# A change to a kernel

A Trainium2 kernel in Tile. Each change is traced through the code before it is run; then its result is given, and at the end why.

## The inputs

From the reference program:

~~~python
D_MODEL = 1024
BATCH = 1
SEQ = 512
DEPTH = 2
NORM_EPS = 1e-6
N_MOD = 6
Q_BLOCK = 128
NEG_INF = -1e30
SSD_HEADS = 16
SSD_HEAD_DIM = 64
SSD_INNER = SSD_HEADS * SSD_HEAD_DIM
SSD_STATE = 128
SSD_GROUPS = 2
SSD_CONV = 4
SSD_CONV_CH = SSD_INNER + 2 * SSD_GROUPS * SSD_STATE
SSD_CHUNK = 128
MLA_HEADS = 8
MLA_Q_RANK = 384
MLA_KV_RANK = 256
MLA_NOPE = 64
MLA_ROPE = 32
MLA_V = 64
ROPE_THETA = 10000.0
GLA_HEADS = 4
GLA_DK = 128
GLA_DV = 256
GLA_GATE_RANK = 16
GLA_GATE_NORM = 16.0
GLA_CHUNK = 64
NSA_HEADS = 8
NSA_GROUPS = 2
NSA_HEAD_DIM = 64
NSA_CMP_BLOCK = 32
NSA_CMP_STRIDE = 16
NSA_CMP_HIDDEN = 256
NSA_SEL_BLOCK = 64
NSA_N_SEL = 16
NSA_WINDOW = 512
NSA_FORCE = 1e4
FFN_HIDDEN = -(-8 * D_MODEL // (3 * 256)) * 256
L0_SIZES = (SSD_INNER, SSD_CONV_CH, SSD_HEADS, MLA_Q_RANK, MLA_KV_RANK, MLA_ROPE)
L0_IN = sum(L0_SIZES)
L0_CAT = SSD_INNER + MLA_HEADS * MLA_V
L1_IN = sum(L1_SIZES)
L1_CAT = GLA_HEADS * GLA_DV + NSA_HEADS * NSA_HEAD_DIM
DEPTH_2 = 1
def setup_inputs(seed=0):
    out = dict(first_inputs(seed))
    for name, value in second_inputs(seed + 1).items():
        if name != "x":
            out[name + "_2"] = value
    for name, value in third_inputs(seed + 2).items():
        if name != "x":
            out[name + "_3"] = value
    return out
def setup_inputs(seed=0):
    import zlib
    import numpy as np
    out = dict(_drawn_inputs(seed))
    spreads = {}
    factors = {'l0_q_a_norm_g': 3.103}
    for name, (base, spread) in spreads.items():
        noise = np.random.default_rng([zlib.crc32(name.encode()), seed]).standard_normal(out[name].shape)
        drawn = base * np.exp(spread * noise) if base else spread * noise
        out[name] = jnp.asarray(drawn.astype(out[name].dtype))
    for name, factor in factors.items():
        out[name] = (out[name] * factor).astype(out[name].dtype)
    return out
~~~

## The kernel

This version passes the check below. Parts that the changes do not touch are left out, as marked.

~~~python
import collections
from contextlib import ExitStack, contextmanager, nullcontext
import numpy as np
import concourse.bass as bass
import concourse.tile as tile
from concourse import mybir
from concourse._compat import with_exitstack
F32 = mybir.dt.float32
F32R = mybir.dt.float32r
I32 = mybir.dt.int32
U32 = mybir.dt.uint32
AF = mybir.ActivationFunctionType
# ... lines 13 to 20 left out
HALVES = (slice(0, T // 2), slice(T // 2, T))
# ... lines 22 to 36 left out
L0_SLOTS = dict(s4=18, xd=2, xdd=1, st=2)
# ... lines 38 to 41 left out
class Core:
    def __init__(self, ctx, tc, a, offs):
# ... lines 44 to 46 left out
        self.cpool, self.wpool, self.tpool, self.hpool = pool("cpool"), pool("wpool"), pool("tpool"), pool("hpool")
# ... lines 48 to 56 left out
        self.mark, self.st, self.pace = None, "a", None
    def load_consts(self, group, queue=None):
        self.consts(group, self.cpool.tile([128, self.a[group].shape[1]], F32, name=group), queue)
        if group == "vec":
            self.vec = self.groups.pop(group)
        else:
            self.ident = self.c("ident")
# ... lines 64 to 68 left out
    def consts(self, group, t=None, queue=None):
        if t is None:
            t = self.s4([128, self.a[group].shape[1]])
# ... lines 72 to 83 left out
    def nm(self, s):
        self.n += 1
        return f"{s}_{self.n}"
    @contextmanager
    def psum(self, **banks):
        with self.tc.tile_pool(name=self.nm("ps"), bufs=1, space=PSUM) as self.xpool:
# ... lines 90 to 97 left out
    def stream(self, st):
        was, self.st = self.st, st
        yield
        self.st = was
    def tmp(self, shape=(128, T), dt=F32):
        return self.spool.tile(list(shape), dt, tag="t" + self.st, name=self.nm("t" + self.st), bufs=self.tmps[self.st])
    def small(self, shape, tag="sm", bufs=8):
        tag += self.st
        return (self.spool if bufs == 1 else self.tpool).tile(list(shape), F32, tag=tag, name=self.nm(tag), bufs=bufs)
    def ps(self, shape=(128, T), st=None):
        st = st or self.st
        st = "a" if st == "d" else st
        return self.xpool.tile(list(shape), F32, tag="p" + st, name=self.nm("p" + st), bufs=self.banks[st])
    def pg(self):
        return self.pp.tile([128, T], F32, tag="pg", name=self.nm("pg"), bufs=2)
    def s4(self, shape=(128, 2, T), dt=F32, tag="s4"):
        return self.spool.tile(list(shape), dt, tag=tag, name=self.nm(tag), bufs=self.nslots[tag] if isinstance(self.nslots, dict) else self.nslots)
    def fa(self, dt=F32, tag="s4"):
        tiles = {}
# ... lines 117 to 123 left out
    def h4(self, i, dt=F32):
        i %= 8
        t = self.hslots[i]
        if t is None or dt != F32R or t.dtype != F32R:
            self.hslots[i] = t = self.hpool.tile([128, 2, T], dt, tag=f"h{i}", name=self.nm("h"), bufs=1)
        return t
    def ha(self, slots, dt=F32):
        tiles = {}
# ... lines 132 to 148 left out
        at = self.tc.cur_priority
# ... lines 150 to 157 left out
        at = self.tc.cur_priority
# ... lines 159 to 164 left out
        at = self.tc.cur_priority
# ... lines 166 to 172 left out
    def wtiles(self, src, blocks):
        nc, n = self.nc, blocks * 128
        raw, hi, lo = (self.wpool.tile([128, 1024], dt, tag=t, name=self.nm(t), bufs=b)[:, :n] for t, dt, b in (("wraw", F32, WB[0]), ("whi", F32R, WB[1]), ("wlo", F32R, WB[1])))
        o = raw
        if len(src.shape) == 4:
            o, src = raw.rearrange("p (m k n) -> p m k n", m=src.shape[0], n=128), src.rearrange("m p k n -> p m k n")
        else:
            o = raw.rearrange("p (k n) -> p k n", k=src.shape[1])
# ... lines 181 to 184 left out
    def wload(self, w, m0, nm, k0, nk):
        out, per = [], max(1, 8 // nk)
        for m in range(0, nm, per):
            n = min(per, nm - m)
# ... lines 189 to 195 left out
        mm(ps, wh, xl, start=False, stop=False)
        self.mm_mark = mm(ps, wl, xh, start=False, stop=last)
        return i
    def gemm(self, w, x, evac, m0=0, nm=None, wide=0, tail=0):
        nm = w.shape[0] - m0 if nm is None else nm
        n = 0
        if wide:
            n = min(3 if getattr(x, "halved", False) else max(4, wide), nm)
            self.gemm_wide(w, x, evac, m0, n)
        for g in range(n, nm - tail, 2):
            self.gemm_group(w, x, evac, m0 + g, min(2, nm - tail - g))
        if tail:
            self.gemm_tail(w, x, evac, m0 + nm - tail, tail)
    def gemm_group(self, w, x, evac, m0, n):
        nk, at = w.shape[2], self.tc.cur_priority
        pss = [self.pg() for _ in range(n)]
# ... lines 212 to 219 left out
    def gemm_tail(self, w, x, evac, m0, n):
        nk = w.shape[2]
        ws = [self.wload(w, m0, n, k0, min(8, nk - k0)) for k0 in range(0, nk, 8)]
        hooks = {HOOK0: f for f in evac.chain}
        for half in HALVES:
            pss = [self.pg() if half.start == 0 or n == 1 else self.ps(st="a") for _ in range(n)]
# ... lines 226 to 238 left out
    def gemm_wide(self, w, x, evac, m0, n):
        nk = w.shape[2]
        pss = [self.pg() if i < 2 else self.ps(st="ab"[i > 3]) for i in range(n)]
        halves = HALVES if getattr(x, "halved", False) else [slice(0, T)]
# ... lines 243 to 267 left out
    def gemm_tok(self, w, x, evac, n0=0, n=None):
        nc = self.nc
        nk, at = w.shape[1], self.tc.cur_priority
        n = w.shape[2] if n is None else n
        pss = [self.pg() if j < 2 else self.ps(st="a") for j in range(4)]
# ... lines 273 to 290 left out
    def split(self, hi, lo, src, scale=None):
# ... lines 292 to 299 left out
    def sq_acc(self, acc, src, first, scale=1.0):
# ... lines 301 to 303 left out
        else:
            s = self.tmp()[:, : src.shape[-1]]
            nc.scalar.activation(s, src, AF.Square, scale=scale)
            nc.vector.tensor_add(acc, acc, s)
    def tok_sums(self, tiles, p=None, first=True, last=True):
# ... lines 309 to 313 left out
    def pow_rstd(self, p, n, eps, pool=False):
        nc = self.nc
        w = p.shape[-1]
# ... lines 317 to 323 left out
        for _ in range(3):
# ... lines 325 to 328 left out
    def rstd_tok(self, tiles, n, eps=EPS, pool=False):
# ... lines 330 to 334 left out
    def bcast_to(self, p, r, j0):
        for j in range(j0, j0 + r.shape[-1]):
            self.nc.tensor.matmul(p[:, j * 128 : j * 128 + 128], r[:, j - j0 : j - j0 + 1].to_broadcast([128, 128]), self.ident, start=True, stop=True)
    def rstd(self, tiles, n, eps=EPS, pool=False):
# ... lines 339 to 348 left out
    def norm_h(self, r, x, gain, shift=None, update=None, h=None, half=slice(0, T)):
# ... lines 350 to 352 left out
        for k in range(KD):
# ... lines 354 to 364 left out
            else:
                self.mark = nc.scalar.activation(hi, t, AF.Identity, bias=shift(k))
                nc.vector.scalar_tensor_tensor(lo, t, shift(k), hi.bitcast(F32), ALU.add, ALU.subtract)
        return h
    def set_rows(self, h):
        if getattr(h, "rtok", None) is not None:
            h.rows = self.spool.tile([128, T], F32, name=self.nm("rows"))
# ... lines 372 to 377 left out
        held = {}
# ... lines 379 to 393 left out
        evac, after = end()
# ... lines 395 to 399 left out
def _cols(w, idx):
    idx = np.asarray(idx)
    assert len(idx) % 128 == 0
    k = w.shape[0] // 128
# ... lines 404 to 407 left out
def _all(w):
    return _cols(w, np.arange(w.shape[1]))
def _tok(w):
    return _f(w.reshape(-1, 128, w.shape[1]).transpose(1, 0, 2))
def _pv(a):
    return a.reshape(-1, 128).T
def _rows(a, at, n=128):
    out = np.zeros((n, a.shape[1] if a.ndim > 1 else 1), a.dtype)
    out[at : at + a.shape[0]] = a.reshape(a.shape[0], -1)
    return out
def _taps(w):
    t, c = w.shape
# ... lines 420 to 431 left out
WEIGHTS = {
    "xT": lambda i: _f(i["x"][0].T.reshape(8, 128, 512).transpose(1, 0, 2)),
    "pos": lambda i: _f(i["positions"]),
# ... lines 435 to 563 left out
CST = {
    "ident": _grid(lambda p, u: p == u, 128),
    "ones": _grid(lambda p, u: p >= 0, 1),
    "rows": _grid(lambda p, u: u // 4 == u % 4, 16),
    "mhalf": _grid(lambda p, u: np.full(p.shape, -0.5), 1),
# ... lines 569 to 606 left out
def _offsets(parts):
    out, at = {}, 0
    for name, a in parts.items():
        out[name] = (at, a.shape[1])
        at += a.shape[1]
# ... lines 612 to 621 left out
class Layer0:
    def l0_rope(self, tab):
        nc = self.nc
        pi = self.tmp(dt=I32)
        nc.scalar.dma_start(pi, self.a["pos"].partition_broadcast(128))
# ... lines 627 to 641 left out
    def conv_evac(self, out, ps, w, taps, bias=None):
        nc = self.nc
        if bias is None:
            nc.scalar.activation(out, ps, AF.Copy, scale=w(taps - 1))
        else:
            nc.scalar.activation(out, ps, AF.Identity, scale=w(taps - 1), bias=bias)
        for s in range(1, taps):
            nc.vector.scalar_tensor_tensor(out[:, s:], ps[:, : T - s], w(taps - 1 - s), out[:, s:], ALU.mult, ALU.add)
    def silu_half(self, out, u):
        nc = self.nc
        t = self.tmp()[:, : u.shape[-1]]
        nc.scalar.activation(t, u, AF.Tanh)
        nc.vector.scalar_tensor_tensor(out, t, 1.0, u, ALU.add, ALU.mult)
    def softplus(self, out, x, shape):
        nc = self.nc
        e = self.tmp(shape)
        nc.scalar.activation(e, x, AF.Abs)
        nc.scalar.activation(e, e, AF.Exp, scale=-1.0)
        nc.scalar.activation(e, e, AF.Ln, bias=1.0)
        nc.vector.scalar_tensor_tensor(out, x, 0.0, e, ALU.max, ALU.add)
    def scan128(self, out, x):
        for t in (slice(c, c + 128) for c in range(0, T, 128)):
            self.nc.vector.tensor_tensor_scan(out[:, t], self.c("rst128")[: x.shape[0]], x[:, t], 0.0, ALU.mult, ALU.add)
    def attn_scores(self, q, k, w, bias, l, m=None):
        nc = self.nc
        s = self.ps()
        nc.tensor.matmul(s[:, :w], q, k, start=True, stop=True)
        p = self.tmp()
        m = self.small([128, 1], tag="m") if m is None else m
        nc.vector.tensor_tensor_reduce(p[:, :w], s[:, :w], bias, -1.0, 3e38, ALU.add, ALU.min, m)
        nc.scalar.activation(p[:, :w], p[:, :w], AF.Exp, bias=m, scale=-1.0, accum_out=l)
        return p
    def attn_pv(self, o, p, w, v, even=True):
        nc = self.nc
        nb = w // 128
        pt = self.ps()
        for b in range(nb):
            nc.tensor.transpose(pt[:, b * 128 : b * 128 + 128], p[:, b * 128 : b * 128 + 128], self.ident)
        st = self.tmp()
        if even:
            nc.scalar.activation(st[:, :w], pt[:, :w], AF.Copy)
        else:
            nc.vector.tensor_copy(st[:, :w], pt[:, :w])
        for b in range(nb):
            nc.tensor.matmul(o, st[:, b * 128 : b * 128 + 128], v(b), start=b == 0, stop=b == nb - 1)
    def pipeline(self, units, steps=1):
        live = []
        for u in [*units, *[None] * steps]:
            live = [g for g in [u, *live] if g is not None and next(g, live) is not live]
        assert not live
# ... lines 692 to 694 left out
    def l0_body(self, h, end):
# ... lines 696 to 706 left out
        def ev_a(m, ps):
# ... lines 708 to 720 left out
            else:
                nc.scalar.activation(dtr, ps[:16], AF.Identity, bias=self.v("l0_dtb")[:16])
# ... lines 723 to 775 left out
        ev, after = end()
# ... lines 777 to 780 left out
    def l0_attention(self, qh, kh, vt):
        nc = self.nc
        po, l = {}, {}
        def unit(i, hd):
            w, blk = 128 * (i + 1), slice(i * 128, i * 128 + 128)
            if hd == 0:
                po[i], l[i] = self.ps(), self.small([128, 8], tag="l")
            p = self.attn_scores(qh(hd)[:, blk], kh(hd)[:, :w], w, self.c("cmask")[:, T - w :], l[i][:, hd : hd + 1])
            yield
            self.attn_pv(po[i][:, hd * 64 : hd * 64 + 64], p, w, lambda b: vt(b)[:, hd * 64 : hd * 64 + 64], hd % 2)
            if hd == 7:
                li, o = l.pop(i), po.pop(i)
                nc.vector.tensor_scalar(li, li, 1e-30, None, ALU.max)
                nc.vector.reciprocal(li, li)
                ot = self.tmp()
                nc.vector.tensor_mul(ot.rearrange("p (h d) -> p h d", d=64), o.rearrange("p (h d) -> p h d", d=64), li.unsqueeze(2).to_broadcast([128, 8, 64]))
                self.attn_out(qh, ot, blk)
        self.pipeline(unit(i, hd) for i in range(4) for hd in range(8))
    def attn_out(self, out, ot, blk):
        nc = self.nc
        p = self.ps()
        for j in range(4):
            nc.tensor.transpose(p[:, j * 128 : j * 128 + 128], ot[:, j * 128 : j * 128 + 128], self.ident)
# ... lines 804 to 806 left out
    def l0_ssd(self, xbc, zs, misc, cs, fill):
# ... lines 808 to 811 left out
        nc.scalar.activation(al, self.v("l0_alog")[:16], AF.Exp)
        nc.vector.tensor_scalar(adt, dt, al, -1.0, ALU.mult, ALU.mult)
        self.scan128(cs, adt)
        pt = self.ps()
        for c in range(4):
            nc.tensor.transpose(pt[:, c * 16 : c * 16 + 16], dt[:, c * 128 : c * 128 + 128], self.ident[:16, :16])
            nc.tensor.transpose(pt[:, 64 + c * 16 : 80 + c * 16], cs[:, c * 128 : c * 128 + 128], self.ident[:16, :16])
        dc = misc[:, 64:192]
        nc.vector.tensor_copy(dc, pt[:, :128])
        dtT, csT = (dc[:, i * 64 : i * 64 + 64].rearrange("p (c h) -> p c h", h=16) for i in range(2))
        pl = self.ps()
        nc.tensor.matmul(pl[:, :64], self.ident[:, 127:128].to_broadcast([128, 128]), dc[:, 64:], start=True, stop=True)
        ecl, dec = misc[:, 192:256], misc[:, 256:320]
        nc.scalar.activation(ecl, pl[:, :64], AF.Exp)
        nc.vector.tensor_sub(dec, pl[:, :64], dc[:, 64:])
        nc.scalar.activation(dec, dec, AF.Exp)
        ecl, dec = (x.rearrange("p (c h) -> p c h", h=16) for x in (ecl, dec))
        h8 = lambda ap: ap.rearrange("p (h d) -> p h d", d=64)
        by4 = lambda ap: ap.rearrange("p (h l) -> p h l", l=128)
        xds, xdds, bgs, sts = {}, {}, {}, {}
        def chunk(c):
            blk = slice(c * 128, c * 128 + 128)
            xd, bg = self.s4([128, 1024], tag="xd"), self.tmp()
            xds[c], bgs[c] = xd, bg
            p = self.ps()
            for g in range(2):
                nc.tensor.matmul(p[:, g * 128 : g * 128 + 128], xbc(8 + g)[:, blk], xbc(10 + g)[:, blk], start=True, stop=True)
                if c < 3:
                    nc.tensor.transpose(p[:, 256 + g * 128 : 384 + g * 128], xbc(8 + g)[:, blk], self.ident)
            nc.vector.tensor_mul(by4(bg[:, :256]), by4(p[:, :256]), self.c("tri").unsqueeze(1).to_broadcast([128, 2, 128]))
            if c < 3:
                nc.scalar.activation(bg[:, 256:], p[:, 256:], AF.Copy)
            for q in range(2):
                p = self.ps()
                for i in range(4):
                    self.pe_mark = nc.tensor.transpose(p[:, i * 128 : i * 128 + 128], xbc(q * 4 + i)[:, blk], self.ident)
                nc.vector.tensor_mul(h8(xd[:, q * 512 : q * 512 + 512]), h8(p), dtT[:, c, q * 8 : q * 8 + 8].unsqueeze(2).to_broadcast([128, 8, 64]))
            if c < 3:
                xdds[c] = self.s4([128, 1024], tag="xdd")
                nc.gpsimd.tensor_tensor(h8(xdds[c]), h8(xd), dec[:, c].unsqueeze(2).to_broadcast([128, 16, 64]), op=ALU.mult)
        def state(c):
            bg, xdd, new = bgs[c], xdds.pop(c), self.s4([128, 1024], tag="st")
            sts[c] = new
            if c:
                nc.gpsimd.tensor_tensor(h8(new), h8(sts[c - 1]), ecl[:, c].unsqueeze(2).to_broadcast([128, 16, 64]), op=ALU.mult)
            for g in range(2):
                gs = slice(g * 512, g * 512 + 512)
                p = self.ps()
                self.pe_mark = nc.tensor.matmul(p, bg[:, 256 + g * 128 : 384 + g * 128], xdd[:, gs], start=True, stop=True)
                if c == 0:
                    nc.scalar.activation(new[:, gs], p, AF.Copy)
                else:
                    nc.vector.tensor_add(new[:, gs], new[:, gs], p)
        def unit(c, b):
            blk, g = slice(c * 128, c * 128 + 128), b // 2
            if b == 0:
                fill(c)
                if c < 3:
                    state(c)
            if b == 2 and c < 3:
                chunk(c + 1)
            bc = self.ps()
            for i in range(4):
                hd = 4 * b + i
                nc.tensor.matmul(bc[:, i * 128 : i * 128 + 128], self.ident[:16, hd : hd + 1].to_broadcast([16, 128]), cs[:, blk], start=True, stop=True)
            e = self.tmp()
            nc.vector.tensor_sub(by4(e), by4(bc), csT[:, c, 4 * b : 4 * b + 4].unsqueeze(2).to_broadcast([128, 4, 128]))
            nc.vector.tensor_scalar(e, e, 0.0, None, ALU.min)
            nc.scalar.activation(e, e, AF.Exp)
            nc.vector.tensor_mul(by4(e), by4(e), bgs[c][:, g * 128 : g * 128 + 128].unsqueeze(1).to_broadcast([128, 4, 128]))
            if c:
                ce = self.tmp()
# ... lines 884 to 890 stand in the diff
                nc.tensor.matmul(o, xds[c][:, hd * 64 : hd * 64 + 64], e[:, i * 128 : i * 128 + 128], start=True, stop=c == 0)
                if c:
                    self.pe_mark = nc.tensor.matmul(o, sts[c - 1][:, hd * 64 : hd * 64 + 64], ce[:, i * 128 : i * 128 + 128], start=False, stop=True)
            for i in range(2):
                y = xbc(2 * b + i)[:, blk]
                nc.vector.scalar_tensor_tensor(y, y, self.v("l0_dskip", 2 * b + i), yp[:, i * 128 : i * 128 + 128], ALU.mult, ALU.add)
            if c == 3:
                nc.vector.tensor_tensor(xbc.pair(b), xbc.pair(b), zs.pair(b), op=ALU.mult)
        chunk(0)
        self.pipeline(unit(c, b) for c in range(4) for b in range(4))
class Layer1:
    def l1_mixer(self, h, end):
        with self.phase("l1", 22, L1_RES):
            return self.l1_body(h, end)
    def l1_body(self, h, end):
        nc, a = self.nc, self.a
        win = a["l1_in"]
        self.consts("cst1")
        gl = self.s4()
        glr, gk2 = gl[:64, 0], gl[:16, 1]
        nc.sync.dma_start(gk2, a["l1_gk2"])
        nq, kv, gqk, gg, bs = self.fa(), self.fa(), self.fa(), self.fa(), self.fa()
        def ev(m, ps):
            if m == 0:
                nc.scalar.activation(glr[:16], ps[:16], AF.Copy)
                nc.scalar.activation(glr[32:56], ps[32:56], AF.Tanh, scale=0.5)
            elif m < 5:
                nc.scalar.activation(nq(m - 1), ps, AF.Copy, scale=self.c("qscale")[:, m - 1 : m])
            elif m < 9:
                nc.vector.tensor_copy(kv(m - 5), ps)
            elif m < 13:
                nc.scalar.activation(gqk(m - 9), ps, AF.Copy, scale=128**-0.5)
            elif m < 17:
                nc.scalar.activation(gqk(m - 9), ps, AF.Copy)
            else:
                nc.scalar.activation(gg(m - 17), ps, AF.Copy, scale=0.5)
                self.silu_half(gg(m - 17), gg(m - 17))
        self.gemm(win, h, ev, 0, 9, wide=True)
        vt = self.s4([128, 4, 256])
        self.gemm_tok(a["l1_v"], self.tok(h), lambda j, ps: nc.vector.tensor_copy(vt[:, j], ps))
        with self.stream("b"):
            wins = [self.nsa_windows(kv(i)) for i in range(2)]
        self.gla_decays(bs, glr, gk2)
        prep = self.nsa_prep(glr, wins)
        for m in range(9, 17, 2):
            self.gemm(win, h, ev, m, 2)
            with self.stream("b"):
                nsa = next(prep)
        gv = [self.s4([128, 1024]) for _ in range(4)]
        for q in range(2):
            self.gemm_tok(a["l1_gv"], self.tok(h), lambda j, ps: nc.vector.tensor_copy(gv[j][:, q * 512 : q * 512 + 512], ps), q * 512, 512)
        self.gemm(win, h, ev, 17, 8)
        self.consts("cst1b")
        with self.stream("b"):
            self.nsa(nq, kv, vt, *nsa)
        self.gla(bs, gqk, gv, gg)
        om, yh = self.parts(), self.parts("h")
        for j in range(4):
            self.split(om.hi(j), om.lo(j), nq(j))
# ... lines 950 to 952 left out
        ev, after = end()
# ... lines 954 to 973 left out
    def l1_compress(self, r, w1, hs):
        nc = self.nc
        pss = self.ps()
        for k0 in (0, 8):
            for m in range(2):
                raw = self.wpool.tile([128, 8, 128], F32, tag="wraw", name=self.nm("wc"), bufs=WB[0])
# ... lines 980 to 988 left out
    def nsa_prep(self, glr, wins):
# ... lines 990 to 993 left out
        hk, hv = (misc[:, 384 + 0 : 512].rearrange("p (m n) -> p m n", m=2) for _ in range(2))
        nc.vector.tensor_scalar(glr[32:56], glr[32:56], 0.5, 0.5, ALU.mult, ALU.add)
        p = self.ps()
        for i in range(4):
            nc.tensor.transpose(p[:, i * 24 : i * 24 + 24], glr[32:56, i * 128 : i * 128 + 128], self.ident[32:56, 32:56])
# ... lines 999 to 1015 left out
        for q in range(4):
            r = slice(q * 32, q * 32 + 32)
            nc.vector.tensor_copy(vc[r, :, q * 64 : q * 64 + 64], p[r, :128].rearrange("p (g d) -> p g d", d=64))
        yield gt, kc, vc
    def nsa(self, nq, kv, vt, gt, kc, vc):
        nc = self.nc
        cd = self.c("cdist").rearrange("p (i n) -> p i n", n=32)
        ots, pos, ls = self.fa(), {}, {}
        def compressed(i):
            blk = slice(i * 128, i * 128 + 128)
            ps = [self.ps(), self.ps()]
            for j in range(4):
                for g in range(2):
                    r = slice(g * 64, g * 64 + 64)
# ... lines 1030 to 1038 left out
            nc.scalar.activation(sc, sc, AF.Exp)
            yield
            nc.vector.tensor_reduce(l, sc, axis=AX.X, op=ALU.add)
            pt = self.ps()
            for g in range(2):
                nc.tensor.transpose(pt[:, g * 128 : g * 128 + 128], sc[:, g * 4 : g * 4 + 4].rearrange("p h n -> p (h n)"), self.ident)
            st = self.tmp()
            nc.vector.tensor_copy(st[:, :256], pt[:, :256])
            po = self.ps()
            for g in range(2):
                nc.tensor.matmul(po[:, g * 256 : g * 256 + 256], st[:, g * 128 : g * 128 + 128], vc[:, g], start=True, stop=True)
            self.nsa_gate(ots(i), po, l, gt[:, i], 0, None)
        def full(i, b, j):
            w, blk = 128 * (i + 1), slice(i * 128, i * 128 + 128)
            if j == 0:
                ls[i, b] = self.small([128, 8], tag="l")
            s, p = [self.ps() for _ in range(2)], [self.tmp() for _ in range(2)]
            m, ms = self.small([128, 2], tag="m"), self.small([128, 2], tag="m")
            for g in range(2):
                r = slice(g * 64, g * 64 + 64)
                nc.tensor.matmul(s[g][:, :w], nq(j)[r, blk], kv(2 + b)[r, :w], start=True, stop=True)
            for g in range(2):
                nc.vector.tensor_tensor_reduce(p[g][:, :w], s[g][:, :w], self.c("ndist")[:, T - w :], -1.0, 3e38, ALU.add, ALU.min, m[:, g : g + 1])
            nc.vector.tensor_mul(ms, m, self.c("slope")[:, j::4])
            for g in range(2):
                h = 4 * g + j
                nc.scalar.activation(p[g][:, :w], p[g][:, :w], AF.Exp, bias=ms[:, g : g + 1], scale=-(2.0 ** -(h + 1)), accum_out=ls[i, b][:, h : h + 1])
            yield
            if j == 0:
                pos[i, b] = self.ps()
            for g in range(2):
                h = 4 * g + j
                self.attn_pv(pos[i, b][:, h * 64 : h * 64 + 64], p[g], w, lambda kb: vt[:, kb, b * 128 + g * 64 : b * 128 + g * 64 + 64], g)
            if j == 3:
                self.nsa_gate(ots(i), pos.pop((i, b)), ls.pop((i, b)), gt[:, i], 1 + b, ots(i))
# ... lines 1074 to 1078 left out
        self.pipeline(units)
# ... lines 1080 to 1088 left out
    def gla_decays(self, bs, glr, gk2):
        nc, es = self.nc, []
        for hd in range(4):
# ... lines 1092 to 1094 left out
            nc.scalar.activation(bs(hd), p, AF.Identity, bias=self.v("l1_bgk", hd))
            nc.scalar.activation(e, bs(hd), AF.Abs)
            last = nc.scalar.activation(e, e, AF.Exp, scale=-1.0)
            es.append(e)
        with self.tc.issue_after(last.ins):
            for e in es:
                nc.scalar.activation(e, e, AF.Ln, bias=1.0)
        for hd, e in enumerate(es):
            nc.vector.scalar_tensor_tensor(e, bs(hd), 0.0, e, ALU.min, ALU.subtract)
            self.scan128(bs(hd), e)
    def gla(self, bs, gqk, gv, gg):
# ... lines 1106 to 1111 left out
        def level(hd, lev):
            b, q, k = bs(hd), gqk(hd), gqk(4 + hd)
# ... lines 1114 to 1116 left out
            if lev < 7:
# ... lines 1118 to 1124 left out
                nc.scalar.activation(f, f, AF.Exp, scale=-S)
                for x, s in ((k, slice(0, hs)), (q, slice(hs, 2 * hs))):
# ... lines 1127 to 1129 left out
            pa = self.pg()
            if lev == 7:
                for c in range(4):
                    nc.tensor.matmul(ch(pa, c), ch(k, c), ch(q, c), start=True, stop=True)
                nc.vector.tensor_mul(at, c4(pa), self.ident.unsqueeze(1).to_broadcast([128, 4, 128]))
# ... lines 1135 to 1140 left out
        def across(hd):
            b, q, k = bs(hd), gqk(hd), gqk(4 + hd)
# ... lines 1143 to 1145 left out
            nc.scalar.activation(qe, b, AF.Exp, scale=S)
# ... lines 1147 to 1150 left out
            nc.scalar.activation(kd, kd, AF.Exp, scale=-S)
# ... lines 1152 to 1154 left out
            for c in range(3):
                nc.tensor.transpose(ch(pk, c), ch(kd, c), self.ident)
            nc.scalar.activation(kt[:, :384], pk[:, :384], AF.Copy)
            st = self.h4(3 * hd + 2).rearrange("p a t -> p (a t)")[:, :768].rearrange("p (c v) -> p c v", c=3)
            for c in range(3):
                p = self.ps()
                nc.tensor.matmul(p[:, :256], ch(kt, c), gv[c][:, hd * 256 : hd * 256 + 256], start=True, stop=True)
                if c == 0:
                    nc.scalar.activation(st[:, 0], p[:, :256], AF.Copy)
                else:
                    nc.vector.scalar_tensor_tensor(st[:, c], st[:, c - 1], eb[:, c : c + 1], p[:, :256], ALU.mult, ALU.add)
            yield
            sq = []
            for v in range(2):
                o = self.ps()
                for c in range(4):
                    nc.tensor.matmul(ch(o, c), gv[c][:, hd * 256 + v * 128 : hd * 256 + v * 128 + 128], ch(at, c), start=True, stop=c == 0)
                    if c:
                        nc.tensor.matmul(ch(o, c), st[:, c - 1, v * 128 : v * 128 + 128], ch(qe, c), start=False, stop=True)
# ... lines 1174 to 1183 left out
        for hd in range(4):
            units += [level(hd, lev) for lev in (7, *range(7))] + [across(hd)]
        self.pipeline(units, 2)
class Block2:
# ... lines 1188 to 1201 left out
    def b2_body(self, h, end):
# ... lines 1203 to 1205 left out
        ca, cc, held = self.fa(), self.fa(), {}
# ... lines 1207 to 1220 left out
        at = self.parts()
# ... lines 1222 to 1245 left out
        def ev_b(b, m, first=False):
            def f(_, ps):
# ... lines 1248 to 1255 left out
            self.gemm(a["b2_attn"], at, ev_b(0, m, True), m, 1)
            self.gemm(a["b2_sc"], sc, ev_b(1, m), m, 1)
        cf = self.parts()
        self.b2_conf_norm(cc, cf)
        for m in range(0, KD, 2):
            self.gemm(w, h, ev_g, 58 + m, 2)
            self.gemm(a["b2_conf"], cf, lambda i, ps: ev_b(i % 2, i)(i, ps), m, 2)
        mh = self.parts()
        for m in range(KD):
            nc.scalar.activation(mh.hi(m), mx(m), AF.Copy, scale=0.5)
            nc.vector.scalar_tensor_tensor(mh.lo(m), mx(m), 0.5, mh.hi(m).bitcast(F32), ALU.mult, ALU.subtract)
        ev, after = end()
        self.gemm(a["b2_o"], mh, ev, wide=True)
        with self.stream("b"):
            return after()
    def b2_conv(self, out, x, j):
        nc = self.nc
        tap = lambda i: self.v("b2_cw", j * 31 + i)
        nc.scalar.activation(out, x, AF.Identity, scale=tap(30), bias=self.v("b2_cb", j))
        for s in range(1, 31):
            nc.vector.scalar_tensor_tensor(out[:, s:], x[:, : T - s], tap(30 - s), out[:, s:], ALU.mult, ALU.add)
    def b2_conf_norm(self, cc, cf):
        nc = self.nc
        m = self.small([128, 8], tag="rs")[:, :4]
        nc.vector.tensor_scalar(m, self.tok_sums([cc(j) for j in range(6)]), 1.0 / 768, None, ALU.mult)
        mu, acc = self.bcast_tok(m), self.tmp()
        for j in range(6):
            nc.vector.tensor_sub(cc(j), cc(j), mu)
            self.sq_acc(acc, cc(j), j == 0)
        r = self.rstd([acc], 768)
        hg = self.small([128, 12], tag="hg", bufs=1)
        nc.vector.tensor_scalar(hg[:, :6], self.v("b2_lg"), 0.5, None, ALU.mult)
        nc.vector.tensor_scalar(hg[:, 6:], self.v("b2_lb"), 0.5, None, ALU.mult)
        for j in range(6):
            u = cc(j)
            nc.vector.tensor_mul(u, u, r)
            nc.scalar.activation(u, u, AF.Identity, scale=hg[:, j : j + 1], bias=hg[:, 6 + j : 7 + j])
            self.silu_half(u, u)
            self.split(cf.hi(j), cf.lo(j), u)
    def b2_attention(self, w, h, at):
        nc, a = self.nc, self.a
        ml = self.small([128, 2, 3, 4, 4], tag="ml", bufs=1)
        nm, ls = ml[:, 0], ml[:, 1]
        ob, qs, ks, vs, bs, pos = [], [], [], [], [], {}
        def project(g):
            q, k, v, bias = self.s4(), self.s4(), self.s4([128, 4, 256]), self.s4([128, 4, 256])
            for l, t in ((qs, q), (ks, k), (vs, v), (bs, bias)):
                l.append(t)
            def ev(m, ps):
                i = (m - 12) % 4
                o = (q, k)[i // 2][:, i % 2]
                if g:
                    o, ps = o.rearrange("p (r l) -> p r l", r=4), ps.rearrange("p (l r) -> p r l", r=4)
                nc.scalar.activation(o, ps, AF.Copy, scale=1.0 if i // 2 else 0.125)
            self.gemm(w, h, ev, 12 + 4 * g, 4)
            if g:
                nc.sync.dma_start(v, self.vd[g - 1].rearrange("(l r) n -> l r n", r=4))
            else:
                self.gemm_tok(a["b2_v"], self.tok(h), lambda j, ps: nc.scalar.activation(v[:, j], ps, AF.Copy), 0, 256)
# ... lines 1315 to 1358 stand in the diff
        nc = self.nc
        ml = [self.s4() for _ in range(3)]
        mt, lt = [t[:4, 0] for t in ml], [t[:4, 1] for t in ml]
        for src, dst in ((nm, mt), (ls, lt)):
            for g in range(3):
                p = self.ps()
                for j in range(4):
                    nc.tensor.transpose(p[:4, j * 128 : j * 128 + 128], src[:, g, j], self.ident)
                o, i = dst[g], p[:4]
                if g:
                    o, i = o.rearrange("p (l r) -> p r l", r=4), i.rearrange("p (r l) -> p r l", r=4)
                nc.vector.tensor_copy(o, i)
        mm = self.tmp([4, T])
        nc.vector.tensor_tensor(mm, mt[0], mt[1], op=ALU.min)
        nc.vector.tensor_tensor(mm, mm, mt[2], op=ALU.min)
        for g in range(3):
            nc.vector.tensor_sub(mt[g], mm, mt[g])
            nc.scalar.activation(mt[g], mt[g], AF.Exp)
            nc.vector.tensor_mul(lt[g], lt[g], mt[g])
        nc.vector.tensor_add(mm, lt[0], lt[1])
        nc.vector.tensor_add(mm, mm, lt[2])
        nc.vector.reciprocal(mm, mm)
        p = self.ps()
        for g in range(3):
            nc.vector.tensor_mul(mt[g], mt[g], mm)
            for j in range(4):
                i = g * 16 + j * 4
                nc.tensor.transpose(p[:, i : i + 4], self.b2_sub(mt[g], g, j), self.ident[:4, :4])
        cf = self.small([128, 48], tag="cf", bufs=1)
        nc.vector.tensor_copy(cf, p[:, :48])
        for g in range(3):
            o = ob[g].rearrange("p j (h d) -> p (j h) d", d=64)
            nc.vector.tensor_mul(o, o, cf[:, g * 16 : g * 16 + 16].unsqueeze(2).to_broadcast([128, 16, 64]))
        for f in range(2):
            p = self.ps()
            for g in range(3):
                for j in range(4):
                    nc.tensor.matmul(self.b2_sub(p, g, j), ob[g][:, j, f * 128 : f * 128 + 128], self.ident, start=g + j == 0, stop=g == 2, skip_group_check=True)
            self.split(at.hi(f), at.lo(f), p)
class Block3:
    def shift_evac(self, out, ps, i):
        nc = self.nc
        nc.scalar.activation(out, ps, AF.Copy, scale=self.omu[:, i : i + 1])
        nc.vector.scalar_tensor_tensor(out[:, 1:], ps[:, : T - 1], self.v("b3_mu", i), out[:, 1:], ALU.mult, ALU.add)
    def head_tok(self, src):
        nc = self.nc
        p = self.ps()
        for j in range(4):
            nc.tensor.matmul(p[:, 2 * j : 2 * j + 2], src[:, j * 128 : j * 128 + 128], self.c("hsel"), start=True, stop=True)
        return p[:, :8]
    def head_rstd(self, src, n, eps):
        return self.head_bcast(self.pow_rstd(self.head_tok(src), n, eps))
    def head_bcast(self, r):
        nc = self.nc
        e = self.tmp()
        nc.vector.tensor_copy(e.rearrange("p (a b) -> p a b", b=64), r.unsqueeze(2).to_broadcast([128, 8, 64]))
        p = self.ps()
        for j in range(4):
            sl = slice(j * 128, j * 128 + 128)
            nc.tensor.matmul(p[:, sl], e[:, sl], self.ident, start=True, stop=True)
# ... lines 1419 to 1428 left out
    def b3_body(self, h, end):
# ... lines 1430 to 1432 left out
        for g in ("cst3", "cst3b"):
            n = a[g].shape[1]
# ... lines 1435 to 1447 left out
        def ev_s(m, ps):
            if m == 0:
                nc.gpsimd.memset(ab, 0.0)
                nc.scalar.activation(ab[:4], ps[:4], AF.Identity, bias=self.v("b3_dtb")[:4])
# ... lines 1452 to 1464 left out
        ry, gq = self.fa(), [self.fa() for _ in range(3)]
# ... lines 1466 to 1517 left out
        ev, after = end()
# ... lines 1519 to 1521 left out
    def rwkv_in(self, w, h, j):
        x = self.fa(tag="s" + self.st)
# ... lines 1524 to 1528 left out
    def rwkv(self, x, j, lora, lt, gs, half, oka, ry):
        nc = self.nc
        kappa = float(np.exp(-0.5))
        H = [slice(0, 64), slice(64, 128)]
        st = "s" + self.st
        E = self.spool.tile([128, 8, 3, 64], F32, tag="rE", name=self.nm("rE"), bufs=2)
        pl, rk = self.small([128, 8], tag="pl", bufs=1), self.small([128, 8], tag="rk", bufs=1)
        r, k, v, s, al, kk, cs, e = (x(i) for i in range(8))
        cols = slice(128 * j, 128 * j + 128)
        p = self.ps()
        nc.tensor.matmul(p, lora[:64, 0, cols], lt[:64], start=True, stop=True)
        nc.scalar.activation(s, p, AF.Tanh, scale=0.5, bias=half[:, j : j + 1])
        nc.scalar.activation(s, s, AF.Identity, scale=0.5, bias=0.5)
        p = self.ps()
        nc.tensor.matmul(p, lora[64:, 0, cols], lt[64:], start=True, stop=True)
        nc.scalar.activation(al, p, AF.Tanh, scale=0.5, bias=half[:, 4 + j : 5 + j])
        sq = self.tmp()
        nc.scalar.activation(kk, k, AF.Copy, scale=self.v("b3_kk", j))
        nc.scalar.activation(sq, kk, AF.Square)
        nc.vector.tensor_mul(kk, kk, self.head_rstd(sq, 1, 1e-6))
        for c in range(8):
            t = slice(64 * c, 64 * c + 64)
            nc.vector.tensor_tensor_scan(cs[:, t], self.c("rst64"), s[:, t], 0.0, ALU.mult, ALU.add)
        nc.vector.tensor_sub(s, cs, s)
        nc.scalar.activation(s, s, AF.Exp, scale=-kappa)
        for o, y, z in zip(self.slots(E, lambda e: 1), self.halves(kk), self.halves(s)):
            nc.vector.tensor_mul(o, y, z)
        nc.scalar.activation(e, cs, AF.Exp, scale=-kappa)
# ... lines 1557 to 1559 left out
        nc.scalar.activation(e, cs, AF.Exp, scale=kappa)
        nc.vector.scalar_tensor_tensor(kk, al, 1.0, kk, ALU.add, ALU.mult)
        BK = self.s4([128, 8, 2, 64], tag=st)
        for o, y, z in zip(self.slots(BK, lambda e: e), self.halves(kk), self.halves(e)):
            nc.vector.scalar_tensor_tensor(o, y, -0.5, z, ALU.mult, ALU.mult)
        nc.scalar.activation(al, al, AF.Identity, scale=half[:, 8 + j : 9 + j], bias=oka[:, j : j + 1])
# ... lines 1566 to 1572 left out
        MM = [self.s4([128, 8, 128], tag=st) for _ in range(2)]
        for b in range(2):
            p = [self.ps() for _ in range(2)]
# ... lines 1576 to 1582 left out
        G, Z = (self.s4([128, 8, 128], tag=st) for _ in range(2))
        for dst, src in ((Z, lambda c: E[:, c, 1 - c % 2 : 3 - c % 2]), (G, lambda c: BK[:, c])):
            for b in range(2):
                p = self.ps()
                for q in range(4):
                    nc.tensor.transpose(p[:, q * 128 : q * 128 + 128], src(4 * b + q).rearrange("p s t -> p (s t)"), self.ident)
                nc.scalar.activation(dst[:, 4 * b : 4 * b + 4].rearrange("p c t -> p (c t)"), p, AF.Copy)
        sysc, outc = [slice(64, 128), slice(0, 64)], [slice(0, 64), slice(64, 128)]
        AB = lambda hp, c: MM[hp][H[c % 2], c, sysc[c % 2]]
        AK = lambda hp, c: MM[hp][H[1 - c % 2], c, sysc[c % 2]]
        XX = self.s4([128, 2, 8, 64], tag=st)
# ... lines 1594 to 1598 left out
        q32 = [slice(0, 32), slice(64, 96)]
# ... lines 1600 to 1623 left out
        for c in range(8):
# ... lines 1625 to 1628 left out
            else:
                nc.scalar.activation(Sl, S, AF.Copy, scale=pl[:, c : c + 1])
                pu = [self.ps() for _ in range(2)]
# ... lines 1632 to 1656 left out
        nc.scalar.activation(y, y, AF.Identity, scale=self.v("b3_lw", j), bias=self.v("b3_lb", j))
# ... lines 1658 to 1667 left out
    def invert(self, X, XT, LT, both):
        nc = self.nc
        H = [slice(0, 64), slice(64, 128)]
# ... lines 1671 to 1693 left out
        a, b = ([slice(64 * e + 32 * i, 64 * e + 32 * i + 32) for e in range(2)] for i in range(2))
        A, B = slice(0, 32), slice(32, 64)
# ... lines 1696 to 1721 left out
    def gdn_decays(self, ab):
# ... lines 1723 to 1726 left out
        nc.scalar.activation(al, self.v("b3_alog")[:4], AF.Exp)
# ... lines 1728 to 1730 left out
        for c in range(4):
            nc.tensor.transpose(p[:, c * 36 : c * 36 + 36], ab[:36, c * 128 : c * 128 + 128], self.ident[:36, :36])
# ... lines 1733 to 1736 left out
        nc.tensor.matmul(p[:, :144], self.ident[:, 127:128].to_broadcast([128, 128]), gb.rearrange("p c h -> p (c h)"), start=True, stop=True)
        gl = p[:, :144].rearrange("p (c h) -> p c h", h=36)[:, :, :4]
        sc = self.small([128, 4, 4, 4], tag="gsc", bufs=1)
        egl, kds, egc, nb = (sc[:, i] for i in range(4))
        nc.scalar.activation(egl, gl, AF.Exp)
        nc.vector.tensor_sub(kds, gl, gcT)
        nc.scalar.activation(kds, kds, AF.Exp)
        nc.scalar.activation(egc, gcT, AF.Exp)
        nc.vector.tensor_scalar(nb, beta, -1.0, None, ALU.mult)
        return gcT, beta, egl, kds, egc, nb
    def gdn(self, heads, gq, dec, ab, gz):
        nc = self.nc
        gcT, beta, egl, kds, egc, nb = dec
        H = [slice(0, 64), slice(64, 128)]
        by = lambda x: x.rearrange("p (c t) -> p c t", t=128)
        ch = lambda x, c: x[:, c * 128 : c * 128 + 128]
        tag = "s" + self.st
        LT, AT, XF = (self.fa(tag=tag) for _ in range(3))
# ... lines 1755 to 1757 left out
        for i, hd in enumerate(heads):
# ... lines 1759 to 1767 left out
            nc.tensor.matmul(pb, self.ident[:4, hd : hd + 1].to_broadcast([4, 128]), ab[:4], start=True, stop=True)
# ... lines 1769 to 1771 left out
            nc.scalar.activation(e, e, AF.Exp)
            nc.scalar.activation(eq, pb, AF.Exp)
# ... lines 1774 to 1778 left out
            for c in range(4):
                nc.vector.scalar_tensor_tensor(ch(LT(i), c), ch(p, c), nb[:, c, hd : hd + 1], ch(es, c), ALU.mult, ALU.mult)
# ... lines 1781 to 1785 left out
            for x, o in ((k, kt(i)), (v, vt(i))):
                p = self.ps()
                for c in range(4):
                    nc.tensor.transpose(ch(p, c), ch(x, c), self.ident)
# ... lines 1790 to 1795 left out
        q32 = [slice(0, 32), slice(64, 96)]
        self.invert(X, XT, lambda e, s, a=False: LT(s // 4).rearrange("p (c t) -> p c t", t=128)[q32[e] if a else H[e], s % 4, H[e]], True)
        pw, pxt, W = self.ps()[H[1]], self.ps()[H[0]], self.tmp()[H[1]]
        for s in range(8):
            sl = slice(s * 64, s * 64 + 64)
            nc.tensor.matmul(pw[:, sl], cut(LT(s // 4), 0, 1)[:, s % 4], X[H[0], s], start=True, stop=True)
        nc.scalar.activation(W, pw, AF.Copy)
        for s in range(8):
            sl = slice(s * 64, s * 64 + 64)
# ... lines 1805 to 1810 left out
        for i, hd in enumerate(heads):
# ... lines 1812 to 1824 left out
        for c in range(4):
            po = self.ps()
            for i, hd in enumerate(heads):
                u, o = ch(U(i), c), ch(po, i)
                if c:
                    p = self.ps()
                    nc.tensor.matmul(p[:, :128], ch(WK(i), c), S[:, i], start=True, stop=True)
                    nc.vector.scalar_tensor_tensor(u, p[:, :128], nb[:, c, hd : hd + 1], u, ALU.mult, ALU.add)
# ... lines 1833 to 1843 left out
        for hd in heads:
# ... lines 1845 to 1849 left out
class Net(Core, Layer0, Layer1, Block2, Block3):
    def ada_unit(self, layer, m):
        nc = self.nc
        for i in (m, m + 1):
            w = self.apool.tile([128, D], F32, tag="wa", name=self.nm("wa"), bufs=1)
# ... lines 1855 to 1928 left out
    def end_gated(self, layer, gate, which, norm, tail, own=True):
        def end():
# ... lines 1931 to 1937 left out
            e = self.tpool.tile([128, 16], F32, tag="e", name=self.nm("e"), bufs=1)
# ... lines 1939 to 1951 left out
            def ev(m, ps, half=slice(0, T)):
# ... lines 1953 to 1970 left out
                if m == KD - 2 and tail == 1:
                    ev.chain = [lambda: others(slice(0, T))]
            def add(t, q, w=None, cols=slice(0, T)):
# ... lines 1974 to 1978 left out
            def last(ps, half, js):
# ... lines 1980 to 1999 left out
                def norm_y():
                    for i, c in enumerate(js):
                        nc.tensor.transpose(q[:, :, c], r[0][:, i * 128 : i * 128 + 128], self.ident[:4, :4])
# ... lines 2003 to 2085 left out
    def end_last(self, out):
        nc = self.nc
        x, acc, sums = self.x_load(), [], {}
        def ev(m, ps, half=slice(0, T)):
# ... lines 2090 to 2128 left out
    def out_sums(self, acc, key, m, src, scale=1.0):
# ... lines 2130 to 2177 left out
def kernel(**inputs):
# ... lines 2179 to 2184 left out
    for name, v in arrays.items():
        args[name] = nc.dram_tensor(f"in_{name}_dram", v.shape, mybir.dt.from_np(v.dtype), kind="ExternalInput").ap()
# ... lines 2187 to 2192 left out
~~~

## The check

Each version is built for the chip and then run in the instruction-level simulator with its race detector on. The run must end, and the outputs must be finite and agree with the reference within bounds. A version can fail by a data race, a semaphore race, a deadlock, NaN or inf, wrong values, a read of memory that it has not written, or a refusal by the build. The simulator fills memory that was never written with NaN and refuses most reads of bytes that still belong to an earlier tile. Tile gives a tile its slot at its first write; tiles of one tag take their slots in the order in which the code first writes them, while other ready work may be reordered; a deadlock over slots is found when the kernel is built. The race detector takes semaphore waits and drains, with what follows from them, as order. Queue order serves between TensorE's matmuls and transposes, except in the row-tile case below; on another engine it does not order a compute instruction's write after an earlier compute instruction's read, whatever the distance. It also counts as data races, when nothing orders them, two engines on one PSUM bank and 32-partition quadrant, reads included; two matmuls from different row tiles of one tiling mode into one bank and quadrant; and two Pool instructions in which different Q7 cores both read or both write the same 16 partitions, the cores being counted from each operand's start partition. A wait on an engine's compute instruction covers its earlier compute instructions. Most reads of SBUF or PSUM bytes last written under another tensor's name are refused, padding included.

## Change 1, to the kernel above

~~~diff
--- before.py
+++ after.py
@@ -884,7 +884,7 @@
                 nc.scalar.activation(ce, bc, AF.Exp)
                 nc.gpsimd.tensor_tensor(by4(ce), by4(ce), xbc(10 + g)[:, blk].unsqueeze(1).to_broadcast([128, 4, 128]), op=ALU.mult)
             yield
-            yp = self.pg()
+            yp = bc
             for i in range(4):
                 hd = 4 * b + i
                 o = yp[(i % 2) * 64 : (i % 2) * 64 + 64, (i // 2) * 128 : (i // 2) * 128 + 128]
@@ -1315,44 +1315,29 @@
             wd = 256 if g == 0 else 128
             for hd in range(4):
                 nc.vector.tensor_scalar(bias[:, hd, :wd], self.c(f"d{g}"), -float(2.0 ** (-8.0 * (4 * g + hd + 1) / 12)), None, ALU.mult)
-        def unit(g, j, t):
-            q, k, v = qs[g][:, t, j * 128 : j * 128 + 128], ks[g][:, t], vs[g]
-            vb = max(j - 1, 0) if g == 0 else j
-            k, wd = k[:, vb * 128 : (j + 1) * 128], (j + 1 - vb) * 128
-            o = 256 - wd if g == 0 else 0
-            s, p = [self.ps() for _ in range(2)], self.tmp()
-            for e in range(2):
-                r = slice(e * 64, e * 64 + 64)
-                nc.tensor.matmul(s[e][:, :wd], q[r], k[r], start=True, stop=True)
-            for e in range(2):
-                hd = 2 * t + e
-                m, pe = nm[:, g, j, hd : hd + 1], p[:, e * wd : e * wd + wd]
-                nc.vector.tensor_tensor_reduce(pe, s[e][:, :wd], bs[g][:, hd, o : o + wd], -1.0, 3e38, ALU.add, ALU.min, m)
-                nc.scalar.activation(pe, pe, AF.Exp, bias=m, scale=-1.0, accum_out=ls[:, g, j, hd : hd + 1])
+        def unit(g, j, hd):
+            r = slice(hd % 2 * 64, hd % 2 * 64 + 64)
+            q, k, v = qs[g][r, hd // 2], ks[g][r, hd // 2], vs[g]
+            if g == 0:
+                vb = max(j - 1, 0)
+                k, bias = k[:, vb * 128 : (j + 1) * 128], bs[g][:, hd, 256 - 128 * (j + 1 - vb) : 256]
+            else:
+                vb, k, bias = j, k[:, j * 128 : j * 128 + 128], bs[g][:, hd, :128]
+            wd = bias.shape[-1]
+            p = self.attn_scores(q[:, j * 128 : j * 128 + 128], k, wd, bias, ls[:, g, j, hd : hd + 1], m=nm[:, g, j, hd : hd + 1])
             yield
-            if t == 0:
+            if hd == 0:
                 pos[g, j] = self.ps()
                 if j == 0:
                     ob.append(self.s4([128, 4, 256]))
-            nb = wd // 128
-            pt, st = self.ps(), self.tmp()
-            for b in range(2 * nb):
-                nc.tensor.transpose(pt[:, b * 128 : b * 128 + 128], p[:, b * 128 : b * 128 + 128], self.ident)
-            if t:
-                nc.scalar.activation(st[:, : 2 * wd], pt[:, : 2 * wd], AF.Copy)
-            else:
-                nc.vector.tensor_copy(st[:, : 2 * wd], pt[:, : 2 * wd])
-            for e in range(2):
-                hd = 2 * t + e
-                for b in range(nb):
-                    nc.tensor.matmul(pos[g, j][:, hd * 64 : hd * 64 + 64], st[:, (e * nb + b) * 128 : (e * nb + b) * 128 + 128], v[:, vb + b, hd * 64 : hd * 64 + 64], start=b == 0, stop=b == nb - 1)
-            if t:
+            self.attn_pv(pos[g, j][:, hd * 64 : hd * 64 + 64], p, wd, lambda b: v[:, vb + b, hd * 64 : hd * 64 + 64])
+            if hd == 3:
                 nc.scalar.activation(ob[g][:, j], pos.pop((g, j))[:, :256], AF.Copy)
         self.b2_values(h)
         for g in range(3):
             project(g)
             with self.stream("b"):
-                self.pipeline(unit(g, j, t) for j in range(4) for t in range(2))
+                self.pipeline(unit(g, j, hd) for j in range(4) for hd in range(4))
         with self.stream("b"):
             self.b2_merge(ob, nm, ls, at)
     def b2_merge(self, ob, nm, ls, at):
~~~

### Trace

1. The hunks, in order.
- Hunk 1, `l0_ssd.unit`: `yp = self.pg()` becomes `yp = bc`. The output matmuls leave tag `pg` (pool `pp`, `bufs=2`) for the unit's own `self.ps()` tile, tag `"p"+st`, `bufs=self.banks[st]`. `bc` now lives across the `yield`.
- Hunk 2, `b2_attention.unit`: one head per unit instead of two. It uses `attn_scores` and `attn_pv`. It touches tags `pb` and `tb`, the slices of `qs`, `ks`, `vs`, `bs`, `nm`, `ls`, and `pos`, `ob`.
- Hunk 3: the pipeline runs 16 units per `g` (`hd in range(4)`) instead of 8.

2. Hunk 1, data. Is `bc` overwritten before its readers finish? Four matmuls write `bc[:, i*128:...]`, all 128 partitions, all 512 columns. Readers: `tensor_sub(by4(e), by4(bc), ...)` on VectorE and, for c>0, `activation(ce, bc, AF.Exp)` on ScalarE. Both are traced before `yield`. The second half then writes `o` into the same tile. Tile tracks write-after-read on one tile and emits the waits. The matmuls also read `e` and `ce`, which derive from those readers, so the data chain itself orders them.

3. Hunk 1, accumulation. The `o` regions: i=0 partitions 0:64, columns 0:128; i=1 64:128, 0:128; i=2 0:64, 128:256; i=3 64:128, 128:256. Each opens with `start=True`, followed at once by its `start=False` partner when c>0. The Trainium skill, page "PSUM — Partial Sum Buffer", states that a first matmul clears the bits over the bank in the quadrants it writes and overwrites its own elements. i=2 clears quadrants 0-1 only after the i=0 pair is complete, and data is kept. Stale bits from the `bc` matmuls therefore add nothing. The final read `yp[:, i*128:i*128+128]`, i in 0..1, covers columns 0:256, all freshly written under the name of `bc`.

4. Hunk 1, row tiles. The `bc` matmuls use 16 partitions from partition 0 (`self.ident[:16, ...]`); the `o` matmuls use 128 rows. Both start at row 0, and step 2's waits through VectorE separate them.

5. Hunk 1, slots. `pipeline` builds `[u, *live]`, so the new unit's first half is traced before the previous unit's second half. Call the first half F and the second S. `bc(n)` is released after S(n)'s `scalar_tensor_tensor`.
- Round (0,0): F: `fill(0)`, `state(0)` with two `ps` tiles, bc(0,0).
- Round (0,1): F: bc(0,1); S(0,0). Two live.
- Round (0,2): F: `chunk(1)` takes three `ps` tiles in turn, then bc(0,2), while bc(0,1) is held; S(0,1). Held bc, one transient freed by its own readers, then the new bc: two at the least.
- Round (1,0): `fill(1)`, `state(1)`, bc(1,0), while bc(0,3) is held.
- Last round: S(3,3) alone.
With two or more banks the held bc plus one rotating slot suffices, since Tile takes slots from the free pool. S(n) needs no later tile of that tag: it reads `xds[c]`, `e`, `ce`, `sts[c-1]`. `state(c)` needs a free `st` slot (`st=2`): `sts[1]` beside `sts[0]`; `sts[2]` waits for `sts[0]`, last read in S(1,3). S(1,3) holds bc(1,3) already, so it proceeds and frees both. The bank count of this stream and the body of `fill` are left out.

6. Does a single bank deadlock? bc(n+1) would wait for S(n), which depends on nothing later, and other ready work may be reordered; the dependency graph has no cycle. Dropping two `pg` uses per round pair only lowers pressure on `pg`.

7. Hunk 2, indices. Old head `hd = 2*t+e` used `qs[g][:, t]` rows `e*64`. New: `r` from `hd % 2`, plane `hd // 2`. hd=0: rows 0:64, plane 0; hd=1: 64:128, plane 0; hd=3: 64:128, plane 1. These match. For g=0: j=0 gives vb=0, k columns 0:128, bias 128:256, wd=128 (old `o = 256-128`); j=1 gives vb=0, k 0:256, bias 0:256; j=3 gives vb=2, k 256:512, bias 0:256. For g>0: vb=j, k `j*128` wide 128, bias `:128`, the part written by `bias[:, hd, :wd]` with wd=128. For g=0 all 256 columns are written.

8. `attn_scores` against the old lines. Same `tensor_tensor_reduce(..., -1.0, 3e38, ALU.add, ALU.min, m)` and same `Exp` with `bias=m, scale=-1.0, accum_out=l`. `m` is passed, so `nm[:, g, j, hd]` is written; `ls` likewise. All 3×4×4 entries are filled before `b2_merge` transposes `src[:, g, j]`.

9. Row tiles in scores. Heads alternate rows 0:64 and 64:128. Each unit takes its own `s = self.ps()`. Could s(hd+1) land in the bank of s(hd)? Only after release, which follows the VectorE read of s(hd), a semaphore chain. Live tiles have distinct banks.

10. `attn_pv`. nb=1 or 2. Transposes fill `pt[:, :w]`; default `even=True` copies on ScalarE, which may read PSUM; `st[:, :w]` is read in blocks b<nb. `v(b)` is `v[:, vb+b, hd*64:...]`, maximum index 3 at g=0, j=3; the lambda closes over the generator's own locals and is called at once. Groups into `pos[:, hd*64:...]` run one head after another, each with `start=b == 0`; earlier heads are finished when the bits clear. At hd=3 the copy reads columns 0:256, all four heads written. `ob.append` fires once per g, at j=0, hd=0.

11. Slots of `pb`. Order: s0, s1, pos, pt0, s2, pt1, s3, pt2, s4, pt3, copy of pos, s5, next pos. `pos` is held over four units, with one transient beside it; each s frees after its reduce, each pt after its copy. The old unit wrote two score tiles and held `pos` across F of the next unit, so the need does not grow. `tb`: p(n), p(n+1), st(n) give three live, as in the old order `p`, next `p`, `st`. st(n) needs pt(n), which needs only p(n) and one bank. s(n+1) frees once p(n+1) has a slot; no cycle at three.

12. ScalarE neighbours. Exp(n+1) then Copy(n) touch different tiles; `ls` columns are distinct, and Tile orders same-tile accesses.

13. Weighing. No certain fault appears. The values of hunk 2 equal the old ones. The riskiest new access is the overwrite of `bc` by the `o` matmuls; it is closed by `start=True` on each region's first matmul and by their reads of `e` and `ce`. The remaining risk is a slot deadlock from holding `bc` longer, resting on unseen bank counts and `fill`; the printed lines show no cycle. The forecast is a pass.

Verdict before the run: it passes the check (chance of passing: 80 in 100).

### Result

The version passed the check. It also gave the right result on a Trainium2 chip.

## Why change 1 passed

A near version deadlocked:

~~~text
DeadlockException: Deadlock detected!
Tile e_958_5069 (needed by I-5070, InstMemset from kernel.py::1940) is waiting for a slot of tag 'e' of pool 'tpool' (bufs=1); all of that tag's slots are held by e_574_2639.
Tile st_495_2237 (needed by I-2238, InstTensorTensor from kernel.py::856) is waiting for a slot of tag 'st' of pool 'l0' (bufs=2); all of that tag's slots are held by st_428_1881, st_459_2043.
Tile pa_498_2245 (needed by I-2246, InstMatmult from kernel.py::876) is waiting for a slot of tag 'pa' of pool 'ps_1' (bufs=2); all of that tag's slots are held by pa_496_2239, pa_497_2242.
[cut]
~~~

From that version to this one (the hunks that bear on the fault; 2 others are left out):

~~~diff
--- before.py
+++ after.py
@@ -885,5 +885,5 @@
                 nc.gpsimd.tensor_tensor(by4(ce), by4(ce), xbc(10 + g)[:, blk].unsqueeze(1).to_broadcast([128, 4, 128]), op=ALU.mult)
             yield
-            yp = self.ps()
+            yp = bc
             for i in range(4):
                 hd = 4 * b + i
~~~

The weak point is the slot chain around `state(2)`. `pipeline` builds `[u, *live]`, so the first half of unit (2,0) is traced before the second half of unit (1,3). `state(2)` needs a third `st` tile with `st=2`. `sts[0]` is freed only after the `sts[c - 1]` matmuls of that second half.

The deciding rule is the check's own: tiles of one tag are first written in code order. The message gives tag `pa` as `bufs=2`.

In the near version, `yp = self.ps()` put the `yp` of unit (1,3) behind the two `p` tiles of `state(2)` and the `bc` of (2,0). Those `p` tiles, `pa_496_2239` and `pa_497_2242` by their consecutive numbers, are freed by `tensor_add(new[:, gs], new[:, gs], p)`. That needs `new`, `st_495_2237` (line 856, the `gpsimd.tensor_tensor` of `state`), which waits on `st_428_1881` and `st_459_2043`. `pa_498_2245`, that `bc` (line 876, the `bc` matmul), gets no slot, so `yp` gets none and `sts[0]` is never freed. The `e` wait is likely downstream. The build gave no program.

`yp = bc` removes that request. Unit (1,3) already holds its bank, finishes, and frees `sts[0]` and `bc`. The earlier kernel was protected by the separate tag `pg`.

Values hold because each `o` region opens with `start=True`. By the Trainium skill, "PSUM — Partial Sum Buffer", that matmul clears stale bits and overwrites.

The trace in hindsight. Step 5 decided it: "S(1,3) holds bc(1,3) already", the link whose absence deadlocked the near version.

Step 2 is false in "the data chain itself orders them", and step 13 repeats it with "their reads of `e` and `ce`". The `start=True` matmul reads only `xds[c]` and `e`. For c>0, its overwrite is ordered after `activation(ce, bc, AF.Exp)` by Tile's write-after-read wait, not by data.

Step 11 is false in its order "pos, pt0", which is the order of the `self.ps()` calls. Slots go by first write, and the transposes write `pt` before the matmul writes `pos`. That `pt` is freed by its copy, so the outcome stands.

Steps 5 and 11 rested on left-out bank counts, `tmp` counts and `fill`. The near version's message gives `pa` two slots, and the pass settles both slot doubts. The single-bank claim of step 6 is not run.

To carry over. When a `pipeline` unit's second half changes where its PSUM output comes from, list the first writes of that tag in trace order. Check that the half which frees a scarce slot, such as `st`, needs no tile queued behind tiles that wait for that slot.
